# A change to a kernel

A Trainium2 kernel in raw Bass. Each change is traced through the code before it is run; then its result is given, and at the end why.

## The inputs

From the reference program:

~~~python
D_MODEL = 1024
BATCH = 1
SEQ = 256
DEPTH = 1
DEC_BATCH = 8
DEC_SEQ = 4
PAST_LEN = 1024
PAGE_SIZE = 128
MLA_HEADS = 8
MLA_NOPE = 64
MLA_ROPE = 32
MLA_V = 64
Q_LORA = 384
KV_LORA = 256
MLA_SCALE = (MLA_NOPE + MLA_ROPE) ** -0.5
DSA_HEADS = 8
DSA_KV_HEADS = 2
DSA_HEAD_DIM = 64
DSA_SCALE = DSA_HEAD_DIM ** -0.5
IDX_HEADS = 8
IDX_DIM = 64
IDX_ROPE = 32
IDX_TOPK_MAX = 256
IDX_W_SCALE = (IDX_HEADS * IDX_DIM) ** -0.5
REL_BUCKETS = 32
REL_MAX_DIST = 128
PEER_HEADS = 8
PEER_NKEYS = 128
PEER_EXPERTS = PEER_NKEYS * PEER_NKEYS
PEER_QDIM = 256
PEER_HALF = PEER_QDIM // 2
PEER_TOPK = 16
PEER_CHUNK = 256
ROPE_THETA = 10000.0
NORM_EPS = 1e-6
Q_BLOCK = 128
SPLITS = (Q_LORA, KV_LORA, MLA_ROPE, DSA_HEADS * DSA_HEAD_DIM, DSA_KV_HEADS * DSA_HEAD_DIM,
          DSA_KV_HEADS * DSA_HEAD_DIM, IDX_HEADS * IDX_DIM, IDX_DIM, IDX_HEADS)
D_IN = sum(SPLITS)
MIX_WIDTH = MLA_HEADS * MLA_V + DSA_HEADS * DSA_HEAD_DIM
kernel_name = 'hybrid_mla_dsa_peer_step'
~~~

The reference program's inputs, by name, type and shape:

~~~text
x_prompt: float32 [1, 256, 1024]
x_sample: float32 [8, 4, 1024]
cache_ckv: float32 [1, 80, 128, 256]
cache_krope: float32 [1, 80, 128, 32]
cache_k: float32 [1, 80, 128, 2, 64]
cache_v: float32 [1, 80, 128, 2, 64]
cache_kidx: float32 [1, 80, 128, 64]
page_table: int32 [8, 8]
rel_bias: float32 [32, 8]
g_attn: float32 [1, 1024]
w_in: float32 [1, 1024, 2024]
g_q: float32 [1, 384]
w_uq: float32 [1, 384, 768]
g_kv: float32 [1, 256]
w_uk: float32 [1, 256, 8, 64]
w_uv: float32 [1, 256, 8, 64]
w_out: float32 [1, 1024, 1024]
g_ffn: float32 [1, 1024]
w_pq: float32 [1, 1024, 2048]
peer_keys: float32 [1, 8, 2, 128, 128]
peer_u: float32 [1, 16384, 1024]
peer_v: float32 [1, 16384, 1024]
g_final: float32 [1024]
~~~

## The kernel

This version passes the check below. Parts that the changes do not touch are left out, as marked.

~~~python
import math
from contextlib import ExitStack
import numpy as np
import concourse.bass as bass
from concourse import mybir
F32 = mybir.dt.float32
U32 = mybir.dt.uint32
I32 = mybir.dt.int32
ALU = mybir.AluOpType
ACT = mybir.ActivationFunctionType
AX = mybir.AxisListType
DM, SEQ, NB, NT, PAST, PAGE = 1024, 256, 8, 4, 1024, 128
NPG = PAST // PAGE
NH, NOPE, ROPE, VD = 8, 64, 32, 64
QL, KVL = 384, 256
KG, HD = 2, 64
HR = NH // KG
IDX = 64
QKD = IDX + ROPE
EPS = 1e-6
MLA_SCALE = (NOPE + ROPE) ** -0.5
# ... lines 22 to 26 left out
P = [128, 128, NB * NT]
ROW0 = [0, 128, 256]
SPL = [QL, KVL, ROPE, NH * HD, KG * HD, KG * HD, NH * IDX, IDX, NH]
ORDER = [6, 7, 8, 0, 2, 1, 4, 5, 3]
OFF = [sum(SPL[j] for j in ORDER[:ORDER.index(i)]) for i in range(len(SPL))]
O_CQ, O_CKV, O_KR, O_QB, O_KB, O_VB, O_QI, O_KI, O_WI = OFF
DIN = sum(SPL)
# ... lines 34 to 38 left out
GU = 1156
WIDE_C, SHORT_C = 753, 33
WD = 383
# ... lines 42 to 48 stand in the diff
CW = 256
RU, RV, RD = 8, 9, 4
PAIR = 2
# ... lines 52 to 55 left out
GB, GRP, BLK, SUB = 4, 2, 256, 4
# ... lines 57 to 62 left out
SHARES = [18 * CHOOSE, FRONT + 12 + 9 * W_PROMPT, FRONT - 8 * CHOOSE + 3 * W_INDEX + 2 * STEPS * sum(W_MID.values())]
# ... lines 64 to 68 left out
for n in range(sum(SLOTS)):
    places = [*range(RU), *(RU + i for i, (a, b) in enumerate(U_GUESTS) if a <= n <= b)]
    last = {p: max([m for m in range(n) if U_PLACE[m] == p], default=-1) for p in places}
    U_PLACE.append(min(places, key=lambda p: (last[p], p)))
# ... lines 73 to 80 left out
for i, n in enumerate(V_END):
# ... lines 82 to 89 left out
def build(nc, inp, cst, out, scr_b, scr_d, scr_s, scr_z2):
    ctx = ExitStack()
    with ctx:
# ... lines 93 to 101 left out
        newmask, rowsum = (wide_c[:, at:at + GRP * 32].rearrange("p (g c) -> p g c", g=GRP) for at in (368, 432))
        first_u = sb("first_u", [128, DM])
        g_turned = sb("g_attn_turned", [128, 8])
        g_ffn_turned = sb("g_ffn_turned", [128, 8])
        g_ffn = sb("g_ffn_sb", [128, DM])
        g_fin = sb("g_fin_sb", [128, DM])
        g_q = sb("g_q_sb", [128, QL])
        g_kv = sb("g_kv_sb", [128, KVL])
# ... lines 110 to 113 left out
        w_uq = sb("w_uq_sb", [128, 3, NH * QKD])
        uk_t = sb("uk_t", [128, HR, KVL])
        w_uv = sb("w_uv_sb", [128, 2, NH * VD])
# ... lines 117 to 123 left out
        third_u = sb("third_u", [128, DM])
# ... lines 125 to 129 left out
        ckv_t = sb("ckv_t", [128, 2, 288])
# ... lines 131 to 136 left out
        u_ring = [first_u[:, :], more_u[:, :], third_u[:, :]] + [rows[:, i, :] for i in range(5)] + [b[:, :] for b in x_b]
        v_ring = [more_v[:, :]] + [rows[:, i, :] for i in (5, 6, 7, 8, 9, 10, 11, 12)]
        v_ring += [u_ring[p] for p in V_END.values()]
# ... lines 140 to 150 left out
        mix_f = sb("mix_t", [128, 1024])
        xn2 = mix_f
        mix_t = [mix_f[:, 0:8 * P[t]].rearrange("p (k n) -> p k n", k=8) for t in range(3)]
        ql_f = sb("ql_t", [128, 2048])
        ql_t = ql_f[:, :].rearrange("p (c h n) -> p c h n", c=2, h=NH)
        qq_t = sb("qq_t", [QKD, NH, 128])
        qn_t = sb("qn_t", [128, HR, 128])
        qb_t = sb("qb_t", [128, HR, 128])
        cq_t = qn_t[:, 0:3, :]
        qp_t = [qb_t, qn_t]
        shared = sb("shared", [128, SHARED])
        used = [0]
        def carve(base, at, parts, *shape):
            n = int(np.prod(shape))
            a = base[0:parts, at:at + n]
# ... lines 166 to 177 left out
        q_nope = region("q_nope", 128, NH * NOPE)
# ... lines 179 to 186 left out
        p_t = [xt_f[:, i * 512:(i + 1) * 512] for i in range(2)]
# ... lines 188 to 207 left out
        ql_s = carve(ql_f, 0, 128, 2, NB, 32)
        i_bias_s = carve(ql_f, 512, 64, SK)
        i_s, bias_s = i_bias_s[0:32, :], i_bias_s[32:64, :]
        q_rope_s = carve(ql_f, 1568, 128, GRP, 128)
# ... lines 212 to 230 left out
        cand = ql_f[:, 0:2 * STAIR].rearrange("p (h c) -> p h c", h=2)
        hot = ql_f[:, 512:1024].rearrange("p (s c) -> p s c", c=16).bitcast(U32)
# ... lines 233 to 238 left out
        first_pq = [f[:, :].rearrange("p (k c) -> p k c", k=8) for f in (kept_pq, ql_f)]
# ... lines 240 to 244 left out
        x_root = [small[0:128, 5 + t:6 + t] for t in range(3)]
        x_in_sb = [x[0], x[1], shared[0:32, DM:2 * DM]]
# ... lines 247 to 252 stand in the diff
        xr = [xr_even[:, :], xr_odd[:, :]]
        banks = [ctx.enter_context(nc.psum_tensor(f"bank{i}", [128, 512], F32)) for i in range(NRING)]
# ... lines 255 to 257 left out
        def take(pe, name):
            n = turn[name] = len(turn)
            if n >= NRING:
                pe.wait_ge(bank_free[n % NRING], n // NRING)
            return banks[n % NRING]
        def full(ins, name):
            ins.then_inc(bank_full[turn[name] % NRING], 1)
        def ready(eng, name):
            n = turn[name]
            eng.wait_ge(bank_full[n % NRING], n // NRING + 1)
            return banks[n % NRING]
        def drained(ins, name):
            ins.then_inc(bank_free[turn[name] % NRING], 1)
        def read_done(eng, name):
            n = turn[name]
            eng.wait_ge(bank_free[n % NRING], n // NRING + 1)
        class Signal:
            def __init__(self, name, steps, unit=1):
                self.sem, self.unit, self.sent = sem(name), unit, 0
                self.at = {k: i + 1 for i, k in enumerate(steps)}
            def send(self, ins, step):
                self.sent += 1
                assert self.at[step] == self.sent, (self.at, step)
                ins.then_inc(self.sem, self.unit)
            def wait(self, eng, step):
                eng.wait_ge(self.sem, self.at[step] * self.unit)
        tiles = [0, 1, 2]
# ... lines 285 to 301 left out
        wslots = [f.rearrange("p (k c) -> p k c", k=8) for f in (wflat[:, 0:2048], wflat[:, 2048:4096], zflat[:, :], ql_f[:, :])]
# ... lines 303 to 310 left out
        bias_row_out = sem("bias_row_stored")
        stored_z = sem("stored_z")
# ... lines 313 to 320 left out
        logits_sb = Signal("logits_sb", list(probs_ready.at) + STEPS_S)
        exps_ready = Signal("exps_ready", list(probs_ready.at) + STEPS_S)
# ... lines 323 to 398 left out
        def mm(o, l, r, start=True, stop=True):
            return T.matmul(o, lhsT=l, rhs=r, start=start, stop=stop, skip_group_check=True)
# ... lines 401 to 403 left out
        def _(pe):
            def bias_rows(c):
                at, w = BIAS_C[c]
                b = take(pe, ("bias", c))
                full(mm(b[0:NH, 0:w], relb, hot_u[:, at:at + w]), ("bias", c))
# ... lines 409 to 481 left out
            def chunk_wait(key):
                if key[1:] == ("pq", 0):
                    return first_pq[0]
                n = CHUNKS.index(key)
# ... lines 486 to 494 left out
            def queries_up(t):
                n = P[t]
                read_done(pe, ("cq", t))
                for c in range(2):
                    b = take(pe, ("q", t, c))
                    for k in range(3):
                        i = mm(b[0:n, 0:384], cq_t[:, k, 0:n], w_uq[:, k, c * 384:(c + 1) * 384], k == 0, k == 2)
                    full(i, ("q", t, c))
            def latent_queries(t):
                n = P[t]
                read_done(pe, ("qn", t))
                for u in range(4):
                    b = take(pe, ("ql", t, u))
                    q, j = u // 2, u % 2
                    for m in range(2):
                        for c in range(2):
                            i = mm(b[:, (2 * c + m) * n:(2 * c + m + 1) * n],
                                   uk_t[j * 64:j * 64 + 64, 2 * q + m, c * 128:(c + 1) * 128],
                                   qn_t[j * 64:j * 64 + 64, 2 * q + m, 0:n])
                    full(i, ("ql", t, u))
# ... lines 515 to 525 left out
            def first_heads_part():
                post_ready.wait(pe, 0)
                b = take(pe, ("kv", 0))
                for j in range(2):
                    tr(b[:, j * 128:j * 128 + 128], ckv_nat[:, 0, j * 128:(j + 1) * 128])
                full(tr(b[:, 384:512], z[:, O_KB:O_KB + 128]), ("kv", 0))
                read_done(pe, ("q", 0, 1))
                b = take(pe, ("qn", 0))
                for r in range(HR):
# ... lines 535 to 537 left out
                for c in range(2):
                    b = take(pe, ("qr", c))
                    for j in range(4):
                        i = tr(b[0:QKD, j * 128:(j + 1) * 128], qq[:, 4 * c + j, :])
# ... lines 542 to 548 stand in the diff
                    i = tr(b[:, r * 128:(r + 1) * 128], qb_pairs[:, r * 128:(r + 1) * 128])
                full(i, ("qb", 0))
                next_tiles_z(0, 0, 1)
            def heads_part(t):
# ... lines 553 to 558 left out
                b = take(pe, ("kv", t))
# ... lines 560 to 562 left out
                full(tr(b[:, 384:384 + n], zs[t][0:n, O_KB:O_KB + 128]), ("kv", t))
                b = take(pe, ("qb", t))
                for r in range(HR):
# ... lines 566 to 573 left out
                for r in range(HR):
# ... lines 575 to 583 left out
                latent_queries(t)
                share(W_HEADS)
            def index_logits(t):
                nk = 128 * (t + 1)
                hp = 512 // nk
                read_done(pe, ("qq", t, 1) if t else ("qi", 1))
                read_done(pe, ("kv", t) if t else ("kk",))
                for g in range(HG[t]):
                    b = take(pe, ("idx", t, g))
                    for j in range(hp):
                        i = mm(b[:, j * nk:(j + 1) * nk], qq_t[0:IDX, g * hp + j, :], kk_t[0:IDX, 0:nk])
                    full(i, ("idx", t, g))
                    share(1)
            def values_up(t):
                n = P[t]
                b = take(pe, ("uv", t))
                for h in range(NH):
                    for c in range(2):
                        i = mm(b[(h % 2) * 64:(h % 2) * 64 + 64, (h // 2) * n:(h // 2 + 1) * n],
                               w_uv[:, c, h * VD:(h + 1) * VD], (o_t if t < 2 else o_s)[:, c, h, 0:n], c == 0, c == 1)
                full(i, ("uv", t))
            def prompt(t):
                nk = 128 * (t + 1)
                hp = 512 // nk
                if t:
# ... lines 609 to 617 stand in the diff
                        sel_ready.wait(pe, t)
# ... lines 619 to 625 stand in the diff
                            i = mm(o, qq_t[IDX:QKD, h, :], kk_t[IDX:QKD, 0:nk], False, True)
                    else:
                        for h, o in part_of:
                            at = h // HR * 64
                            i = mm(o, qb_t[at:at + 64, h % HR, :], kb_t[at:at + 64, 0:nk], h == g * hp, t == 0)
                        for h, o in part_of if t else []:
                            i = mm(o, ident[:, :], iscore[:, 0:nk], False, True)
                    full(i, (kind, t, g))
                def probs(n, kind, g):
                    probs_ready.wait(pe, (kind, t, g))
                    b = take(pe, (kind + "pt", t, g))
                    for j in range(4):
                        i = tr(b[:, j * 128:(j + 1) * 128], s_b[n % 2][:, j * 128:(j + 1) * 128])
# ... lines 639 to 645 stand in the diff
                                for k in range(t + 1):
                                    i = mm(b[:, j * 128:(j + 1) * 128], ckv_nat[:, k, c * 128:(c + 1) * 128],
                                           p_t[n % 2][:, (j * (t + 1) + k) * 128:(j * (t + 1) + k + 1) * 128],
                                           k == 0, k == t)
                            full(i, ("ol", t, g, c))
                    else:
                        b = take(pe, ("od", t, g))
                        for j in range(hp):
                            h = g * hp + j
                            for k in range(t + 1):
                                i = mm(b[(h // HR) * 64:(h // HR) * 64 + 64, j * 128:(j + 1) * 128],
                                       v_nat[:, k, (h // HR) * 64:(h // HR) * 64 + 64],
                                       p_t[n % 2][:, (j * (t + 1) + k) * 128:(j * (t + 1) + k + 1) * 128],
                                       k == 0, k == t)
                        full(i, ("od", t, g))
                logits(*steps[0])
                if t == 0:
# ... lines 663 to 665 left out
                    logits(*steps[2])
                    attend(0, *steps[0])
                    probs(1, *steps[1])
# ... lines 669 to 678 stand in the diff
                    first_wo_product(0, 0, 2)
                    attend(3, *steps[3])
                    first_wo_product(0, 2, 4)
                    read_done(pe, ("od", 0, 1))
                    return
                for n in range(2 * HG[t] + 1):
# ... lines 685 to 692 left out
                    if n == HG[t] + 1:
                        read_done(pe, ("ol", t, HG[t] - 1, 1))
                        values_up(t)
                    share(W_PROMPT)
                read_done(pe, ("uv", t))
                read_done(pe, ("od", t, HG[t] - 1))
            def sample():
# ... lines 700 to 726 left out
                def logits(kind, e):
# ... lines 728 to 733 left out
                    if kind == "m":
                        if last:
                            mm(n, ident[:, :], newmask[:, g, :], True, False)
                            for c in range(2):
                                mm(n, group(ql_s[:, c, :, :], g), ckv_t[:, c, new], False, False)
# ... lines 739 to 784 left out
                read_done(pe, ("ql", 2, 3))
# ... lines 786 to 802 left out
                for kind in "md":
# ... lines 804 to 808 left out
                    if kind == "d":
                        fold("m", 1)
                        read_done(pe, ("mfold", 1))
                        values_up(2)
# ... lines 813 to 846 left out
            def wo_product(c, t):
                b = take(pe, ("wo", c, t))
                for half in range(2):
                    key = (t, "out", 2 * c + half)
                    w = chunk_wait(key)
# ... lines 852 to 937 left out
            pe.wait_ge(hot_in, HOT_IN)
# ... lines 939 to 952 left out
            pe.wait_ge(post_in, POST_IN)
# ... lines 954 to 957 left out
            for t in tiles:
# ... lines 959 to 963 left out
                if t < 2:
                    if t == 0:
                        pe.wait_ge(consts_in, CONSTS_IN)
# ... lines 967 to 1008 left out
        def _(act):
            def copy(name, o, i, last=True, scale=1.0):
                c = A.activation(o, i, ACT.Copy, scale=scale)
                if last:
                    drained(c, name)
# ... lines 1014 to 1064 left out
            def split(a, m, n):
                return a.rearrange("p (a b) -> p a b", a=m)[:, :, 0:n]
            def x_evac(what, t):
                o = xt[t]
                for c in range(2):
                    b = ready(act, (what, t, c))
                    copy((what, t, c), o[:, 4 * c:4 * c + 4, :], split(b[:, 0:4 * P[t]], 4, P[t]))
# ... lines 1072 to 1078 left out
            def cq_evac(t):
                n = P[t]
                b = ready(act, ("cq", t))
                copy(("cq", t), cq_t[:, :, 0:n], split(b[:, 0:3 * n], 3, n))
            def queries_up(t):
                n = P[t]
                for c in range(2):
                    b = ready(act, ("q", t, c))
                    heads = b[0:n, 0:384].rearrange("p (h d) -> p h d", d=QKD)
                    copy(None, q_nope[0:n, c * 256:(c + 1) * 256].rearrange("p (h d) -> p h d", d=NOPE),
                         heads[:, :, 0:NOPE], False)
                    copy(("q", t, c), q_rope[0:n, c * 128:(c + 1) * 128].rearrange("p (h d) -> p h d", d=ROPE),
                         heads[:, :, NOPE:QKD])
            def first_heads_part():
                b = ready(act, ("kv", 0))
                copy(None, ckv_t[:, :, 0:128], split(b[:, 0:256], 2, 128), False)
                copy(("kv", 0), kb_t[:, 0:128], b[:, 384:512])
                b = ready(act, ("qn", 0))
                copy(("qn", 0), qn_t[:, :, :], split(b[:, :], 4, 128))
                for c in range(2):
                    b = ready(act, ("qr", c))
# ... lines 1100 to 1109 stand in the diff
                n, r0 = P[t], ROW0[t]
                cq_evac(t)
                queries_up(t)
                b = ready(act, ("kv", t))
                copy(None, ckv_t[:, :, r0:r0 + n], split(b[:, 0:256], 2, n), False)
                copy(None, kk_t[:, r0:r0 + n], b[0:QKD, 256:256 + n], False)
                copy(("kv", t), kb_t[:, r0:r0 + n], b[:, 384:384 + n])
                b = ready(act, ("qb", t))
                copy(("qb", t), qb_t[:, :, 0:n], split(b[:, 0:4 * n], 4, n))
# ... lines 1119 to 1124 left out
                copy(("qn", t), qn_t[:, :, 0:n], split(b[:, 0:4 * n], 4, n))
                for c in range(2):
                    b = ready(act, ("qq", t, c))
                    if t < 2:
                        copy(("qq", t, c), qq_t[:, 4 * c:4 * c + 4, 0:n], split(b[0:QKD, 0:4 * n], 4, n))
# ... lines 1130 to 1134 left out
                for u in range(4):
                    b = ready(act, ("ql", t, u))
                    h = 4 * (u // 2) + u % 2
                    if t < 2:
                        copy(("ql", t, u), ql_t[:, :, h:h + 3:2, 0:n],
                             b[:, 0:4 * n].rearrange("p (c j n) -> p c j n", c=2, j=2))
                    else:
                        for c in range(2):
                            copy(("ql", t, u), free(ql_s[:, c, 0, NT * h:NT * h + 1], (2 * NT, 2), (32, NB), (1, NT)),
                                 free(b[:, 64 * c:64 * c + 1], (32, 2), (NT, NB), (1, NT)), c == 1, MLA_SCALE)
                share(W_HEADS)
            def prompt(t):
                nk = 128 * (t + 1)
                hp = 512 // nk
# ... lines 1149 to 1155 stand in the diff
                        s = s_b[n % 2][:, j * nk:(j + 1) * nk]
                        i = A.activation(s, s, ACT.Exp, bias=small[:, 32 + 8 * (n % 2) + j:33 + 8 * (n % 2) + j],
                                         accum_out=small[:, 48 + 8 * (n % 2) + j:49 + 8 * (n % 2) + j])
                    exps_ready.send(i, (kind, t, g))
                def turned(n, kind, g):
# ... lines 1161 to 1170 stand in the diff
                                 b[:, 0:hp * 128].rearrange("p (a b) -> p a b", b=128))
                    else:
                        b = ready(act, ("od", t, g))
                        g2, r = g * hp // HR, g * hp % HR
                        copy(("od", t, g), mix_t[t][g2 * 64:g2 * 64 + 64, 4 + r:4 + r + hp, :],
                             b[g2 * 64:g2 * 64 + 64, 0:hp * 128].rearrange("p (a b) -> p a b", b=128))
                def values():
# ... lines 1178 to 1198 stand in the diff
                        exps(n, *steps[n])
                    if n < HG[t]:
                        for r in range(TOPK_P // 8 // HG[t]):
# ... lines 1202 to 1205 left out
                    if n == HG[t] + 1:
                        values()
                    share(W_PROMPT)
            def sample():
# ... lines 1210 to 1217 left out
                def exps(kind, e):
# ... lines 1219 to 1223 left out
                    elif kind == "d":
# ... lines 1225 to 1240 left out
                def folded(kind, g):
                    k = ready(act, (kind + "fold", g))
                    for c in range(2):
# ... lines 1244 to 1247 left out
                        else:
                            half = slice(c * 64, c * 64 + 64)
                            o = mix_t[2][half, 4:8, qr].rearrange("p h (b t) -> p h b t", b=GB)
                            i = free(k[half, c * 16:c * 16 + 1], (NT, HR), (32, GB), (1, NT))
# ... lines 1252 to 1254 left out
                for kind in "md":
# ... lines 1256 to 1258 left out
                    for e in range(STEPS):
# ... lines 1260 to 1264 left out
                        if kind == "m" and e == 0:
                            act.wait_ge(stored_z, 240)
# ... lines 1267 to 1274 left out
                    if kind == "m":
                        k = ready(act, ("uv", 2))
                        act.wait_ge(y_out, 16)
                        copy(("uv", 2), mix_t[2][:, 0:4, :], split(k[:, 0:128], 4, 32))
# ... lines 1279 to 1283 left out
            def queries(c, t):
# ... lines 1285 to 1295 left out
                elif c > 1:
                    ready(act, ("sc", c - 2 if t or c > 2 else "b", t))
                copy(name, qp_t[c % 2][:, :, 0:P[t]], split(b[:, 0:4 * P[t]], 4, P[t]))
            act.dma_start(g_turned[:, :], inp["g_attn"]).then_inc(first_in, 16)
            act.dma_start(relb, inp["rel_bias"]).then_inc(hot_in, 16)
# ... lines 1301 to 1310 left out
            for c in range(1, 4):
# ... lines 1312 to 1316 left out
                if c == 1:
                    for half in range(2):
                        b = ready(act, ("qi", half))
                        copy(("qi", half), qq_t[0:IDX, 4 * half:4 * half + 4, :], split(b[0:IDX, :], 4, 128))
# ... lines 1321 to 1327 left out
            for t in tiles:
# ... lines 1329 to 1342 left out
                if t == 0:
                    act.wait_ge(consts_in, CONSTS_IN)
                    b = ready(act, ("x2", 0, 1))
                    for k in range(4):
                        copy(("x2", 0, 1), xt[0][:, 4 + k, :], b[:, 128 * k:128 * k + 128], k == 3, g_ffn_turned[:, 4 + k:5 + k])
# ... lines 1348 to 1394 left out
        def _(dve):
# ... lines 1396 to 1456 left out
            def values(t):
                n, zt = P[t], zs[t]
                return V.tensor_copy(v_nat[0:n, t, :], zt[0:n, O_VB:O_VB + 128])
# ... lines 1460 to 1502 left out
            def normalise(key, s, width, heads, c):
                exps_ready.wait(dve, key)
# ... lines 1505 to 1512 left out
            def prompt(t):
                nk = 128 * (t + 1)
                hp = 512 // nk
# ... lines 1516 to 1547 left out
                def logits(n, kind, g):
                    b = ready(dve, (kind, t, g))
                    if n >= 2:
                        k2, g2 = steps[n - 2]
# ... lines 1552 to 1605 left out
            def sample():
# ... lines 1607 to 1625 left out
                    drained(V.tensor_scalar(relu_s[g], k[:, :], 0.0, wcol[:, g:g + 1], ALU.max, ALU.mult), ("is", b, g))
# ... lines 1627 to 1638 left out
                def shifts(kind, g):
                    at = SUB * g
                    m = small[:, 32 + at:32 + at + SUB]
                    logits_sb.wait(dve, (kind, at + SUB - 1))
# ... lines 1643 to 1645 left out
                def unite(kind, g):
                    at, w = SUB * g, KVL if kind == "m" else 128
                    f, m = small[:, 64 + at:64 + at + SUB], small[:, 76:76 + SUB]
                    exps_ready.wait(dve, (kind, at + SUB - 1))
# ... lines 1650 to 1791 left out
            dve.wait_ge(first_in, FIRST_IN)
# ... lines 1793 to 1813 left out
            dve.wait_ge(norm_in, NORM_IN)
            cq_ready.send(first_norm(z[:, O_CQ:O_CQ + QL], QL, 0, g_q[:, :], cqn[:, :], ("q", 0)), 0)
            read_done(dve, ("z", 2, 0))
            first_norm(z[:, O_CKV:O_CKV + KVL], KVL, 1, g_kv[:, :], ckv_nat[:, 0, :], ("z", 0))
            post_ready.send(values(0), 0)
            x_turned(2)
            dve.wait_ge(wide_in, 16)
            for t in tiles:
# ... lines 1822 to 1842 left out
                if t == 0:
                    dve.wait_ge(consts_in, CONSTS_IN)
                    b = ready(dve, ("x2", 0, 0))
                    drained(V.tensor_tensor(xt[0][:, 0:4, :], b[:, :].rearrange("p (a b) -> p a b", a=4),
                                            free(g_ffn_turned[:, 0:1], (1, 4), (0, 128)), ALU.mult), ("x2", 0, 0))
                rms(x[t][0:n, :], g_ffn[0:n, :], xn2[0:n, :], ("h", t), xn2_ready, t)
                share(W_IN)
                for c in range(4):
# ... lines 1851 to 1857 left out
                    elif t == 1:
                        best_keys(t, 2 * c, 2, ("sc", c, t))
                        choose(t, c, lambda: share(CHOOSE))
                    elif c:
# ... lines 1862 to 1885 left out
        def _(pool):
            at, w = BIAS_C[2]
            read_done(pool, ("bias", 2))
            nc.gpsimd.dma_start(scr_b[:, at:at + w], bias_row[2]).then_inc(bias_row_out, 16)
            pool.wait_ge(bias_row_out, 16)
# ... lines 1891 to 1896 left out
            for c in range(2):
                at, w = BIAS_C[c]
                read_done(pool, ("bias", c))
                nc.gpsimd.dma_start(scr_b[:, at:at + w], bias_row[c]).then_inc(bias_row_out, 16)
            pool.wait_ge(bias_row_out, 16 * 3)
            nc.gpsimd.dma_start(scr_s.rearrange("(h t) c -> h t c", h=NH), bass.AP(scr_b.tensor, 0, [[GU, NH], [0, NT], [1, WS]])
                                ).then_inc(scr_s_out, 16)
            def fetch_v(n):
# ... lines 1905 to 1913 left out
                elif n in V_END:
                    pool.wait_ge(dots_done, max(m for m in range(N_SLOTS) if U_PLACE[m] == V_END[n]) + 1)
                elif n >= RV:
                    pool.wait_ge(sums_done, V_LAST[n] // PAIR + 1)
                nc.gpsimd.indirect_dma_start(
                    out=v_ring[V_PLACE[n]], out_offset=None, in_=inp["peer_v"],
                    in_offset=bass.IndirectOffsetOnAxis(ap=eid[t][:, n - BASE[t]:n - BASE[t] + 1], axis=0)
                ).then_inc(v_in[V_PLACE[n]], 16)
            for t in tiles:
                for j in range(SLOTS[t]):
# ... lines 1924 to 1934 left out
                    nc.gpsimd.indirect_dma_start(
                        out=u_ring[U_PLACE[n]], out_offset=None, in_=inp["peer_u"],
# ... lines 1937 to 1942 left out
        def _(sp):
            def load(o, i, s):
                sp.dma_start(o, i).then_inc(s, 16)
            def bcast(src, n):
                return bass.AP(src.tensor, src.offset, [[0, 128], [1, n]])
# ... lines 1948 to 1957 stand in the diff
                if (w, c) == ("in", 0):
                    for q in range(4):
                        load(lodge[0][:, 1024 * q:1024 * q + 1024], inp["w_in"][:, 1024 * q:1024 * q + 1024], (w_in_part + lodge_in)[q])
                elif w == "in":
                    load(lodge[i][:, 0:8 * ZC[c]], inp["w_in"][:, 4096 * c:4096 * c + 8 * ZC[c]], lodge_in[i])
                else:
                    load(lodge[i].rearrange("p (h c) -> p h c", h=2),
                         inp["w_" + w][2 * c:2 * c + 2, :, :].rearrange("h p c -> p h c"), lodge_in[i])
            def chunk(n):
                t, w, c = CHUNKS[n]
                load(wslots[place(n)].rearrange("p k c -> p (k c)"), inp["w_" + w][c, :, :], w_in_slot[place(n)])
# ... lines 1969 to 1975 left out
            def chunks(t, w, first, last, ids=0):
                for c in range(first, last):
# ... lines 1978 to 1981 left out
                    for i in range(len(page_of), len(page_of) + ids):
                        page_of.append(sp.value_load(page_sb[0:1, i:i + 1], min_val=0,
                                                     max_val=inp["cache_kv"].shape[0] - 1))
            def store_rows(t):
                n, zt = P[t], zs[t]
                post_ready.wait(sp, t)
                for name, src in (("ckv", ckv_nat[0:n, t, :]), ("kr", kk[0:n, IDX:QKD]), ("k", zt[0:n, O_KB:O_KB + 128]),
                                  ("v", zt[0:n, O_VB:O_VB + 128]), ("ki", kk[0:n, 0:IDX])):
                    o = out[name + "_p"][t * 128:(t + 1) * 128, :] if t < 2 else out[name + "_s"]
                    sp.dma_start(o, src).then_inc(stored_z, 16)
            def page(table, pg, o, arrived):
                sp.dma_start(o, table[bass.ds(pg, 1), :, :].rearrange("a p c -> p (a c)")).then_inc(arrived, 16)
            def page_id(at):
                return sp.value_load(page_sb[0:1, at], min_val=0, max_val=inp["cache_kv"].shape[0] - 1)
            def index_pages(k):
                for b in range(GB):
                    for p in range(4):
                        page(inp["cache_kidx"], page_of[b * NPG + 4 * k + p],
                             ki_t[k][b % 2 * IDX:(b % 2 + 1) * IDX, b // 2, p * PAGE:(p + 1) * PAGE], idx_in[k])
                with sp.Fori(GB // 2, NB // 2) as i:
                    for b in range(2):
                        for p in range(4):
                            page(inp["cache_kidx"], page_id(bass.ds(i * (2 * NPG) + (b * NPG + 4 * k + p), 1)),
                                 ki_f[k][b * IDX:(b + 1) * IDX, bass.ds(i * 512 + p * PAGE, PAGE)], idx_in[k])
            def step_ids(e):
                return [page_id(slice(at, at + 1)) for q in range(GB) for p in range(2)
                        for at in [(e // SUB * GB + q) * NPG + e % SUB * 2 + p]]
            def step_pages(kind, e, ids=None):
                for q in range(GB):
                    for p in range(2):
                        pg = ids[2 * q + p] if ids else page_of[q * NPG + e % SUB * 2 + p]
                        if kind == "m":
                            page(inp["cache_ckv"], pg, nat_c[e % 3][:, q, p, :], lat_in[e % 3])
                            page(inp["cache_krope"], pg, kr_t[e % 3][32 * q:32 * q + 32, p * PAGE:(p + 1) * PAGE], lat_in[e % 3])
                        else:
                            page(inp["cache_kv"], pg, nat_c[(3, 2, 0, 1)[e % 4]][:, q, p, :], kv_in[e % 4])
# ... lines 2018 to 2026 left out
            load(x[1][:, :], inp["x_prompt"][0, 128:256, :], x_in[1])
            load(x_in_sb[2], inp["x_sample"].rearrange("b t d -> (b t) d"), x_in[2])
# ... lines 2029 to 2033 left out
            for o, i in post_consts:
# ... lines 2035 to 2037 left out
            load(page_sb[:, :], inp["page_table"].rearrange("(o b) p -> o (b p)", o=1), page_ids_in)
            load(keys_t[:, 0:8, :], inp["peer_keys"][:, 0:8, :], keys_in)
            for k, o in enumerate(loose):
                load(o, inp["w_out_last"][:, DM * k:DM * k + DM], loose_in)
            def quarters(parts, w, c, first, end, arrived):
                for q in range(first, end):
                    load(parts[q], inp["w_" + w][2 * c + q // 2, :, 1024 * (q % 2):1024 * (q % 2) + 1024], arrived)
            quarters(OUT_0, "out", 0, 0, 2, out_0_in)
            load(kept_pq[:, :], inp["w_pq"][0, :, :], first_pq_in)
            def store_z2(c):
                read_done(sp, ("z2", c))
                for q in range(4):
                    m = min(128, ZC[c] - 128 * q)
                    at = 512 * c + 128 * q
                    sp.dma_start(scr_z2[:, at:at + m], z2_kept[c][32 * q:32 * q + 32, 0:m]).then_inc(z2_out, 16)
            store_rows(0)
# ... lines 2054 to 2060 stand in the diff
            quarters(PQ_1, "pq", 1, 0, 4, pq_1_in)
            for c in range(4):
                store_z2(c)
# ... lines 2064 to 2066 left out
            load(keys_t[:, 8:16, :], inp["peer_keys"][:, 8:16, :], keys_in)
            load(g_fin[:, :], bcast(inp["g_final"], DM), g_fin_in)
# ... lines 2069 to 2073 left out
            ready(sp, ("uv", 1))
            sp.wait_ge(stored_z, 160)
# ... lines 2076 to 2089 left out
            load(x[2][0:P[2], :], inp["x_sample"].rearrange("b t d -> (b t) d"), x_in[2])
# ... lines 2091 to 2102 left out
            for e in range(STEPS):
                ids = step_ids(e) if e >= SUB else None
                if e == 0:
                    sp.wait_ge(stored_z, 240)
                    sp.wait_ge(queries_ready, 1)
                elif e < 4:
# ... lines 2109 to 2118 left out
            for q in range(4):
                load(g_fin[32 * q:32 * q + 32, 0:256],
                     bass.AP(inp["g_final"].tensor, inp["g_final"].offset + 256 * q, [[0, 32], [1, 256]]), g_fin_in)
            output(2)
            sp.wait_ge(y_out, 16 * 6)
            sp.wait_ge(stored_z, 240)
def shape_constants():
# ... lines 2126 to 2151 left out
    c = {
        "ident": np.eye(128),
        "rope": rope.reshape(3, 128, 64).transpose(1, 0, 2),
        "wide": np.concatenate([tri, sel, np.tile(np.arange(16), (128, 1)), newmask.reshape(128, -1), rowsum.reshape(128, -1),
                                np.concatenate([rep.reshape(32, -1), np.tile(fan, (1, 2)), np.zeros((64, 256))], 0),
# ... lines 2157 to 2161 left out
def laid_out(inputs):
    a = {k: np.asarray(v) for k, v in inputs.items()}
    def columns(w):
        return w.reshape(8, 128, -1, CW).transpose(2, 1, 0, 3).reshape(-1, 128, 8 * CW)
    w_in = a["w_in"][0].reshape(8, 128, DIN)
    w_in = np.concatenate([np.split(w_in, np.cumsum(SPL)[:-1], 2)[i] for i in ORDER], 2)
    a["w_in"] = np.concatenate([w_in[:, :, 512 * c:512 * c + n].transpose(1, 0, 2).reshape(128, -1) for c, n in enumerate(ZC)], 1)
    half = NH * VD
    mixed = a["w_out"][0, half:].reshape(KG, HR, HD, DM).transpose(1, 0, 2, 3).reshape(half, DM)
    a["g_attn"] = a["g_attn"][0].reshape(8, 128).T
    a["g_ffn_turned"] = a["g_ffn"][0].reshape(8, 128).T
# ... lines 2173 to 2178 stand in the diff
    a["peer_keys"] = a["peer_keys"][0].transpose(3, 0, 1, 2).reshape(128, 2 * NH, KEYS)
    pool = a["cache_k"].shape[1]
    a["cache_ckv"] = a["cache_ckv"][0]
    a["cache_krope"] = a["cache_krope"][0].transpose(0, 2, 1)
    a["cache_kidx"] = a["cache_kidx"][0].transpose(0, 2, 1)
    a["cache_kv"] = np.concatenate([a.pop("cache_k")[0].reshape(pool, PAGE, 128).transpose(0, 2, 1),
# ... lines 2185 to 2191 stand in the diff
           "v_s": (32, 128), "ki_s": (32, IDX)}
SHAPES = [(1, SEQ, DM), (NB, NT, DM), (1, 1, SEQ, KVL), (1, 1, SEQ, ROPE), (1, 1, SEQ, KG, HD), (1, 1, SEQ, KG, HD),
          (1, 1, SEQ, IDX), (1, NB, NT, KVL), (1, NB, NT, ROPE), (1, NB, NT, KG, HD), (1, NB, NT, KG, HD),
          (1, NB, NT, IDX)]
def kernel(**inputs):
# ... lines 2197 to 2199 left out
    arrays, inp, cst, out = {}, {}, {}, {}
    laid = laid_out(inputs)
    for name in INPUTS:
        a = np.ascontiguousarray(laid[name])
        arrays[f"in_{name}"] = a
        inp[name] = nc.dram_tensor(f"in_{name}", a.shape, mybir.dt.from_np(a.dtype), kind="ExternalInput").ap()
    inp["peer_u"], inp["peer_v"] = (inp[n].rearrange("l e d -> (l e) d") for n in ("peer_u", "peer_v"))
    for name, a in shape_constants().items():
        arrays[f"const_{name}"] = a
        cst[name] = nc.dram_tensor(f"const_{name}", a.shape, F32, kind="ExternalInput").ap()
# ... lines 2210 to 2215 left out
    build(nc, inp, cst, out, scr_b, scr_d, scr_s, scr_z2)
    r = run(nc, [arrays], core_ids=[0])
    return tuple(r.results[0][f"out_{n}"].reshape(s) for n, s in zip(OUTPUTS, SHAPES))
~~~

## The check

Each version is built for the chip and then run in the instruction-level simulator with its race detector on. The run must end, and the outputs must be finite and agree with the reference within bounds. A version can fail by a data race, a semaphore race, a deadlock, NaN or inf, wrong values, a read of memory that it has not written, or a refusal by the build. The simulator fills memory that was never written with NaN and refuses most reads of bytes that still belong to an earlier tile.

## Change 1, to the kernel above

~~~diff
--- before.py
+++ after.py
@@ -42,7 +42,7 @@
 SHIFTS = 16
 BIAS_C = [(0, 386), (386, 386), (772, GU - 772)]
 WS = 1031
-FIRST_IN, HOT_IN, NORM_IN, POST_IN, CONSTS_IN = 16, 16 * 2, 16 * 2, 16 * 2, 16 * 4
+FIRST_IN, HOT_IN, NORM_IN, POST_IN, CONSTS_IN = 16, 16 * 2, 16 * 2, 16 * 2, 16 * 5
 NRING = 4
 SHARED = 4800
 NW = 2
@@ -247,6 +247,9 @@
         xt_in = [xt[0], rows_f[:, 12288:13312].rearrange("p (k n) -> p k n", k=8), xt_2[:, :].rearrange("p (k n) -> p k n", k=8)]
         hot_u = ql_f[0:32, 0:GU]
         relb = small[0:32, 120:128]
+        w_uk_c = third_u[:, :].rearrange("p (c n) -> p c n", c=2)
+        kn_t = ql_f[:, 0:512].rearrange("p (r n) -> p r n", r=HR)
+        v_up = ql_f[:, 512:1024]
         bias_row = [mix_f[0:NH, 0:386], mix_f[0:NH, 386:772], bias_df[0:NH, 0:GU - 772]]
         acc = ctx.enter_context(nc.psum_tensor("acc", [128, DM], F32))
         xr_even = ctx.enter_context(nc.psum_tensor("xr_even", [128, DM], F32))
@@ -542,7 +545,12 @@
                     full(i, ("qr", c))
                 bias_rows(0)
                 bias_rows(1)
-                latent_queries(0)
+                read_done(pe, ("kv", 0))
+                b = take(pe, ("kn",))
+                for r in range(HR):
+                    for c in range(2):
+                        i = mm(b[:, r * 128:(r + 1) * 128], w_uk_c[:, c, r * 128:(r + 1) * 128], ckv_t[:, c, 0:128], c == 0, c == 1)
+                full(i, ("kn",))
                 first_ready.wait(pe, "qb")
                 b = take(pe, ("qb", 0))
                 for r in range(HR):
@@ -609,9 +617,14 @@
                     index_logits(t)
                 else:
                     next_tiles_z(0, 1, 2)
-                read_done(pe, ("ql", t, 3))
-                if t == 0:
+                    b = take(pe, ("vv",))
+                    for c in range(2):
+                        i = mm(b[:, :], ckv_t[:, c, 0:128], w_uv[:, c, :], c == 0, c == 1)
+                    full(i, ("vv",))
+                    read_done(pe, ("kn",))
                     read_done(pe, ("qb", 0))
+                if t:
+                    read_done(pe, ("ql", t, 3))
                 steps = [(kind, g) for kind in "md" for g in range(HG[t])]
                 def logits(kind, g):
                     if t and kind == "d" and g == 0:
@@ -619,7 +632,10 @@
                     b = take(pe, (kind, t, g))
                     part_of = [(g * hp + j, b[:, j * nk:(j + 1) * nk]) for j in range(hp)]
                     if kind == "m":
-                        for h, o in part_of:
+                        for h, o in sorted(part_of, key=lambda a: a[0] % 2) if t == 0 else []:
+                            at = h % 2 * 64
+                            mm(o, qn_t[at:at + 64, h // 2, :], kn_t[at:at + 64, h // 2, :], h == g * hp, False)
+                        for h, o in part_of if t else []:
                             mm(o, ql_t[:, 0, h, :], ckv_t[:, 0, 0:nk], h == g * hp, False)
                             mm(o, ql_t[:, 1, h, :], ckv_t[:, 1, 0:nk], False, False)
                         for h, o in part_of:
@@ -639,7 +655,15 @@
                     full(i, (kind + "pt", t, g))
                 def attend(n, kind, g):
                     read_done(pe, (kind + "pt", t, g))
-                    if kind == "m":
+                    if kind == "m" and t == 0:
+                        read_done(pe, ("vv",))
+                        b = take(pe, ("om", g))
+                        for j in range(hp):
+                            h = g * hp + j
+                            i = mm(b[h % 2 * 64:h % 2 * 64 + 64, j // 2 * 128:j // 2 * 128 + 128], v_up[:, h * VD:(h + 1) * VD],
+                                   p_t[n % 2][:, j * 128:(j + 1) * 128])
+                        full(i, ("om", g))
+                    elif kind == "m":
                         for c in range(2):
                             b = take(pe, ("ol", t, g, c))
                             for j in range(hp):
@@ -669,10 +693,9 @@
                     logits(*steps[3])
                     attend(1, *steps[1])
                     probs(2, *steps[2])
-                    read_done(pe, ("ol", 0, 1, 1))
-                    values_up(0)
                     attend(2, *steps[2])
-                    read_done(pe, ("uv", 0))
+                    for g in range(2):
+                        read_done(pe, ("om", g))
                     pe.wait_ge(loose_in, 16 * 4)
                     first_wo_product(1, 0, 4)
                     probs(3, *steps[3])
@@ -1100,10 +1123,8 @@
                     copy(("qr", c), qq_t[IDX:QKD, 4 * c:4 * c + 4, :], split(b[IDX:QKD, :], 4, 128))
                 bias_rows(0)
                 bias_rows(1)
-                for u in range(4):
-                    b = ready(act, ("ql", 0, u))
-                    h = 4 * (u // 2) + u % 2
-                    copy(("ql", 0, u), ql_t[:, :, h:h + 3:2, :], b[:, :].rearrange("p (c j n) -> p c j n", c=2, j=2))
+                b = ready(act, ("kn",))
+                copy(("kn",), kn_t[:, :, :], split(b[:, :], 4, 128))
                 b = ready(act, ("qb", 0))
                 copy(("qb", 0), qb_t[:, :, :], split(b[:, :], 4, 128))
             def heads_part(t):
@@ -1149,7 +1170,8 @@
                 steps = [(k, g) for k in "md" for g in range(HG[t])]
                 if t:
                     index_relus(t)
-                act.wait_ge(stored_z, 80 * (t + 1))
+                if t:
+                    act.wait_ge(stored_z, 80 * (t + 1))
                 def exps(n, kind, g):
                     logits_sb.wait(act, (kind, t, g))
                     for j in range(hp):
@@ -1161,10 +1183,13 @@
                     b = ready(act, (kind + "pt", t, g))
                     if n >= 2:
                         k2, g2 = steps[n - 2]
-                        ready(act, ("ol", t, g2, 1) if k2 == "m" else ("od", t, g2))
+                        ready(act, ("od", t, g2) if k2 == "d" else ("ol", t, g2, 1) if t else ("om", g2))
                     copy((kind + "pt", t, g), p_t[n % 2][:, :], b[:, :])
                 def outputs(kind, g):
-                    if kind == "m":
+                    if kind == "m" and t == 0:
+                        b = ready(act, ("om", g))
+                        copy(("om", g), mix_t[0][:, 2 * g:2 * g + 2, :], split(b[:, 0:256], 2, 128))
+                    elif kind == "m":
                         for c in range(2):
                             b = ready(act, ("ol", t, g, c))
                             copy(("ol", t, g, c), o_t[:, c, g * hp:(g + 1) * hp, :],
@@ -1178,21 +1203,23 @@
                     b = ready(act, ("uv", t))
                     copy(("uv", t), mix_t[t][:, 0:4, :], b[:, :].rearrange("p (a b) -> p a b", b=128))
                 if t == 0:
+                    b = ready(act, ("vv",))
+                    copy(("vv",), v_up, b[:, :])
                     A.activation(small[:, 14:15], eps, ACT.Exp)
                     exps(0, *steps[0])
                     turned(0, *steps[0])
                     exps(1, *steps[1])
+                    act.wait_ge(bias_row_out, 16 * 3)
                     outputs(*steps[0])
                     turned(1, *steps[1])
                     exps(2, *steps[2])
                     outputs(*steps[1])
                     turned(2, *steps[2])
                     exps(3, *steps[3])
-                    act.wait_ge(bias_row_out, 16 * 3)
-                    values()
                     outputs(*steps[2])
                     turned(3, *steps[3])
                     outputs(*steps[3])
+                    act.wait_ge(stored_z, 80)
                     A.activation(small[:, 14:15], eps, ACT.Sqrt)
                 for n in range(2 * HG[t] + 1 if t else 0):
                     if n < 2 * HG[t]:
@@ -1948,10 +1975,10 @@
             sp.dma_start(x[0][:, :], inp["x_prompt"][0, 0:128, :]).then_inc(x_in[0], 16)
             load(ident[:, :], cst["ident"], ident_in)
             norm_consts = [(g_q[:, :], bcast(inp["g_q"], QL)), (g_kv[:, :], bcast(inp["g_kv"], KVL))]
-            post_consts = [(w_uq[:, :, :], inp["w_uq"]), (uk_t[:, :, :], inp["w_uk"])]
+            post_consts = [(w_uq[:, :, :], inp["w_uq"]), (w_uk_c, inp["w_uk_c"])]
             assert 16 * len(norm_consts) == NORM_IN and 16 * len(post_consts) == POST_IN
             consts = [(g_ffn_turned[:, :], inp["g_ffn_turned"]), (short_c[:, :], cst["short"]), (g_ffn[:, :], bcast(inp["g_ffn"], DM)),
-                      (w_uv[:, :, :], inp["w_uv"])]
+                      (w_uv[:, :, :], inp["w_uv"]), (uk_t[:, :, :], inp["w_uk"])]
             assert 16 * len(consts) == CONSTS_IN
             def lodge_columns(w, c):
                 i = [k for k in range(4) if (w, c) in LODGED[k]][0]
@@ -2054,7 +2081,7 @@
             ready(sp, ("qr", 1))
             sp.wait_ge(stored_z, 80)
             quarters(OUT_0, "out", 0, 2, 4, out_0_in)
-            ready(sp, ("uv", 0))
+            ready(sp, ("om", 1))
             load(ql_f[:, :], inp["w_pq"][1, :, :], first_pq_in)
             ready(sp, ("wo", 1, 0))
             ready(sp, ("wo", 0, 0))
@@ -2173,6 +2200,7 @@
     a["w_out"] = columns(np.concatenate([a["w_out"][0, 0:half], mixed], 0))
     a["w_out_last"] = a["w_out"][2:4].reshape(2, 128, 8, CW).transpose(1, 2, 0, 3).reshape(128, -1)
     a["w_pq"] = columns(a["w_pq"][0])
+    a["w_uk_c"] = a["w_uk"][0].reshape(2, 128, NH * NOPE).transpose(1, 0, 2)
     a["w_uk"] = a["w_uk"][0].reshape(KVL, HR, 128).transpose(2, 1, 0)
     a["w_uq"] = a["w_uq"][0].reshape(3, 128, -1).transpose(1, 0, 2)
     a["w_uv"] = a["w_uv"][0].reshape(2, 128, -1).transpose(1, 0, 2)
@@ -2185,7 +2213,7 @@
                                     a.pop("cache_v")[0].reshape(pool, PAGE, 128)], 2)
     return a
 INPUTS = ["x_prompt", "x_sample", "cache_ckv", "cache_krope", "cache_kv", "cache_kidx", "page_table",
-          "rel_bias", "g_attn", "w_in", "g_q", "w_uq", "g_kv", "w_uk", "w_uv", "w_out", "w_out_last", "g_ffn", "g_ffn_turned", "w_pq", "peer_keys",
+          "rel_bias", "g_attn", "w_in", "g_q", "w_uq", "g_kv", "w_uk", "w_uk_c", "w_uv", "w_out", "w_out_last", "g_ffn", "g_ffn_turned", "w_pq", "peer_keys",
           "peer_u", "peer_v", "g_final"]
 OUTPUTS = {"y_p": (SEQ, DM), "y_s": (32, DM), "ckv_p": (SEQ, KVL), "kr_p": (SEQ, ROPE), "k_p": (SEQ, 128),
            "v_p": (SEQ, 128), "ki_p": (SEQ, IDX), "ckv_s": (32, KVL), "kr_s": (32, ROPE), "k_s": (32, 128),
~~~

### Trace

1. The diff, in order.
- `CONSTS_IN` goes from 16*4 to 16*5.
- `w_uk_c` views `third_u` as [128,2,512]. `kn_t` is `ql_f[:, 0:512]` and `v_up` is `ql_f[:, 512:1024]`.
- PE first heads: the four `ql` takes become one `("kn",)`. The `read_done` of `qn` inside `latent_queries(0)` goes.
- PE prompt(0): a `("vv",)` take is added, with a wait on `kn`; the wait on `qb` stays.
- m logits at t=0 use K=64 products of `qn_t` and `kn_t`, sorted by head parity.
- attend at t=0: one `("om", g)` bank replaces two `ol` banks, and `values_up(0)` goes.
- ACT: copies of `kn`, `vv` and `om`. The `bias_row_out` wait moves earlier and the `stored_z` 80 wait moves to the end.
- SP: `w_uk_c` goes into post_consts, `uk_t` into consts, and the `ql_f` reload waits on `om` 1.
- Host: `w_uk_c` is laid out and added to INPUTS.

2. Load counts. post_consts still has two entries, so 32 matches `POST_IN`. consts has five entries, so 80 matches. PE, ACT and DVE all wait by the constant's name. `kn` reads `w_uk_c` after `pe.wait_ge(post_in, POST_IN)`. `w_uv` was already read inside prompt(0) by the removed `values_up(0)`, and `vv` sits in the same function, behind `pe.wait_ge(consts_in, CONSTS_IN)` in the tile loop. `uk_t` is next read by `latent_queries` at t≥1, later on PE.

3. Layout of `w_uk_c`. `reshape(2, 128, 512).transpose(1, 0, 2)` is taken before `a["w_uk"]` is rebound. Row c*128+p lands at [p, c, :], matching `ckv_t[:, c, 0:128]`. Columns r*128.. hold heads 2r and 2r+1, the pairing that `uk_t` has in `reshape(KVL, HR, 128)`. K and M are 128, N is 128, and four blocks fill one 2 KiB bank.

4. Does `qn_t` lose its wait? Let `qn` be ring index a. Then qr0 is a+1, qr1 a+2, bias0 a+3, bias1 a+4, kn a+5 and qb a+6. `take` of bias1 waits for the drain of a, which is the `qn` copy. The takes of kn and qb wait for the drains of qr0 and qr1, so the rope rows of `qq_t` are ordered too. The ring's own waits replace the removed line.

5. `kn_t` and `v_up` overlap `hot_u` (`ql_f[0:32, 0:1156]`). bias_rows 0 and 1 read it on PE before `kn`; matmuls complete in program order, and ACT copies only after `ready(act, ("kn",))`. `vv` is later still. PE reads `kn_t` after `read_done(pe, ("kn",))` and `v_up` after `read_done(pe, ("vv",))`. SP reloads `ql_f` after `ready(sp, ("om", 1))`. All `kn_t` reads (m0, m1) and `v_up` reads (om0, om1) are by then complete on PE.

6. Values of the m logits. At t=0, hp=4. For g=0 the sort gives heads 0, 2, 1, 3; for g=1 it gives 4, 6, 5, 7. The first head carries `h == g * hp`, so the bank's bits are cleared once. The others find clear bits in their own 128 columns and overwrite, then the rope product adds. Old `latent_queries` used head 2(2q+m)+j with rows j*64, so `h % 2 * 64` and `h // 2` index the same data.

7. Do two row tiles write one bank? Heads 0 and 2 use rows 0–63, while heads 1 and 3 use rows 64–127, all into one bank and all quadrants, with no wait at the 2→1 boundary. The Trainium skill's PSUM page says two TensorE writes from different row tiles into one bank × quadrant can collide on the chip. The old `latent_queries` kept one row half per bank, as the t=0 d logits do. The parity sort leaves one such boundary per bank. Their columns are disjoint and they are on one queue. Whether the simulator's detector treats same-queue matmuls as concurrent across row tiles is not shown by the printed lines. This stays open as the main risk.

8. The om products. `v_up` is [keys, 512] = ckvᵀ·w_uv over two c steps, filling one bank. Head h=4g+j writes partitions h%2*64 and columns j//2*128 with start true. Each is complete in one matmul, so clearing bits loses no data. The evacuation of 256 columns goes to `mix_t[0][:, 2g:2g+2]`, which equals the old h//2 placement. These are column tiles with full K, a permitted sharing.

9. Ring order in prompt(0). The printed takes include vv, m0, d0 (steps[2]), om0, mpt1, d1, om1, dpt0 and od0. Lines 663 to 665 are left out; they can hold m1 and mpt0. With those, d0 needs vv drained, and ACT copies vv first. dpt0 needs om0 drained: `outputs(*steps[0])` precedes `turned(1)`, which attend(1) already awaited. `read_done(pe, ("om", g))` for g=1 needs outputs(steps[1]), which is ahead of turned(2), already met by attend(2). No cycle is found. `turned` at n=2,3 waits `om` 0,1 before rewriting `p_t[n % 2]`; correct.

10. The `bias_row_out` move. Bias rows 0 and 1 occupy `mix_f[0:8, 0:772]`, and `mix_t[0]` aliases them. The first write is now `om` 0, and the wait for 48 stands just above `outputs(*steps[0])`. Pool's three stores depend on bias drains made earlier, so the visible chain is not circular.

11. The later `stored_z` 80. store_rows(0) reads `ckv_nat`, `kk` and `z`. In prompt(0) ACT now writes `v_up`, `p_t`, `s_b`, `small` and `mix_t`; `o_t` is no longer written there. DVE already wrote `s_b` for the first two steps without passing through ACT's wait. Later tiles follow the retained wait at the end, and SP has its own. Allocation lines for some regions are left out.

12. Other users of `third_u`. The u gather needs ids computed after tile 0's attention, long after `kn` has read the weights. Whether another staged load uses it is in left-out lines. PSUM and SBUF totals do not grow.

13. No certain fault was found. The riskiest new access is the pair of row halves in one m bank; PE program order and disjoint columns argue for it, while the chip rule argues against it. Next is `qn_t`, closed by `take` of bias1. A pass is forecast, with a bank conflict as the likeliest alternative.

Verdict before the run: it passes the check (chance of passing: 66 in 100).

### Result

The version failed with a data race.

~~~text
PsumBankConflict: PSUM bank conflict (core 0): PE WRITE(bank0) and the earlier PE WRITE(bank0) both use PSUM bank 4, partitions 0-31, and nothing orders them: the earlier instruction is PE instruction #118 and engine PE is only synchronized with PE instructions through #112. PSUM collision: two Tensor Engine matmuls from different row tiles (stationary operands at SBUF partitions 0 and 64, tiling mode 64x128) write the same PSUM bank quadrant (partitions 0-127 and 0-127) without ordering. The PE array runs different row tiles of one tiling mode concurrently; on trn2 this is NRT error 1004 (PSUM_COLLISION) at 4 or more fp32 columns per matmul and silently wrong sums at 1-2 columns.
Prior Instruction I-227 :  PE Matmult out=[dt.float32@bank0_set+256:[[512, 128], [1, 128]]] in=[dt.float32@ql_t_set+128:[[2048, 64], [1, 128]], dt.float32@qn_t_set+128:[[512, 64], [1, 128]]] start_tensor_calc=False stop_tensor_calc=False tile_size=(64, 128) tile_position=(0, 0) 
Current Instruction I-228 :  PE Matmult out=[dt.float32@bank0_set+128:[[512, 128], [1, 128]]] in=[dt.float32@ql_t_set+131072:[[2048, 64], [1, 128]], dt.float32@qn_t_set+32768:[[512, 64], [1, 128]]] start_tensor_calc=False stop_tensor_calc=False tile_size=(64, 128) tile_position=(64, 0) 
~~~

## Trying a fix

Step 7 found it: I-227 is head 2 from `qn_t` partition 0, I-228 head 1 from partition 64, both writing `bank0`. PE is synchronized only through #112, short of #118. The even-head products must complete before the odd ones; a wait there keeps the head layout.

~~~diff
--- before.py
+++ after.py
@@ -314,4 +314,5 @@
         bias_row_out = sem("bias_row_stored")
         stored_z = sem("stored_z")
+        even_rows = sem("even_rows")
         x_root_ready = Signal("x_root_ready", tiles)
         cq_ready = Signal("cq_ready", tiles)
@@ -635,5 +636,8 @@
                         for h, o in sorted(part_of, key=lambda a: a[0] % 2) if t == 0 else []:
                             at = h % 2 * 64
-                            mm(o, qn_t[at:at + 64, h // 2, :], kn_t[at:at + 64, h // 2, :], h == g * hp, False)
+                            i = mm(o, qn_t[at:at + 64, h // 2, :], kn_t[at:at + 64, h // 2, :], h == g * hp, False)
+                            if h == g * hp + 2:
+                                i.then_inc(even_rows, 1)
+                                pe.wait_ge(even_rows, g + 1)
                         for h, o in part_of if t else []:
                             mm(o, ql_t[:, 0, h, :], ckv_t[:, 0, 0:nk], h == g * hp, False)
~~~

Heads 2 and 6 are the last even ones, so counts 1 and 2 close both banks before any row-64 product, rope included. The increment precedes its wait on PE, so no cycle arises. One more semaphore is taken, and the total lies in left-out lines. The larger risk is a fault this one hid: K=64 products followed by K=32 rope products, the moved `stored_z` wait, or `ql_f` reuse. A pass is likelier than not. Chance of passing: 75 in 100.

The patched version passed the check.

The run confirms that completing the even-head products before the odd ones removes the conflict, and that no other fault was hidden behind it in the simulator; the patched version was not run on a chip. The patch cures the fault with one wait per bank. It gives up the overlap of row halves at that boundary and takes one more semaphore, while the K=64 products, `kn_t` and `v_up` stay.

## Why change 1 failed

The rule stands in the message and on the Trainium skill's PSUM page: row tiles of one tiling mode run concurrently and may not write one bank quadrant without ordering. Disjoint columns do not help, because the clash is by bank and quadrant.

Before the change the t=0 m logits contracted all 128 rows of `ql_t`, so the latent products of a bank had no second row tile.

A chip would likely be harmed too: the page measured error 1004 at four or more fp32 columns, and each product here has 128. This kernel on a chip: not run.

The trace in hindsight. Step 7 found the exact place, "no wait at the 2→1 boundary", and cited the rule. It then left the fault open on "Whether the simulator's detector treats same-queue matmuls as concurrent". Step 13 weighed "PE program order and disjoint columns" in its favour.

Neither protects. The Trainium skill's tensor engine page shows different row tiles starting about 4 ns apart, with only their starts and ends kept in order. With `sorted(part_of, ...)`, `at = h % 2 * 64` and the single `b = take(pe, (kind, t, g))`, that settled a fault on every schedule.

Step 7 itself noted the protection elsewhere: `latent_queries` takes a bank per `u` with one `j`, and the t=0 d logits use `h // HR * 64`, one half per bank.

Step 7 did not weigh the rope product `qq_t[IDX:QKD, h, :]`, which contracts 32 rows from partition 64 into the same bank. In the patched version it comes after `pe.wait_ge(even_rows, g + 1)`, so the products of rows 0-63 in its bank are complete; the odd heads that precede it start at partition 64 as it does.

To carry over. When a change splits a contraction into row tiles of fewer than 128 rows, list the start partition of every matmul into each PSUM bank: two row tiles of one tiling mode in one bank quadrant need ordering, and neither queue order nor disjoint columns supplies it.
